# A change to a kernel

A Trainium2 kernel in raw Bass. Each change is traced through the code before it is run; then its result is given, and at the end why.

## The inputs

From the reference program:

~~~python
D_MODEL = 1024
BATCH = 1
SEQ = 128
DEPTH = 2
DEC_BATCH = 1
DEC_SEQ = 256
PAST_LEN = 128
GRID_W = 64
EPS = 1e-6
N_EVEN = (DEPTH + 1) // 2
N_ODD = DEPTH // 2
ML_HEADS = 4
ML_DK = 128
ML_DV = 128
ML_CHUNK = 64
MLA_HEADS = 8
MLA_Q_RANK = 384
MLA_KV_RANK = 256
MLA_NOPE = 64
MLA_ROPE = 32
MLA_V = 64
ATTN_BLOCK = 128
ROPE_BASE = 10000.0
SSD_HEADS = 8
SSD_P = 64
SSD_GROUPS = 2
SSD_N = 128
SSD_CHUNK = 64
GDN_HEADS = 4
GDN_DK = 128
GDN_DV = 128
GDN_CHUNK = 64
CONV_W = 5
MOE_GROUPS = 4
MOE_PER_GROUP = 8
MOE_EXPERTS = MOE_GROUPS * MOE_PER_GROUP
MOE_TOPK = 2
MOE_FF = 256
ML_W = ML_HEADS * ML_DK
MLA_OUT = MLA_HEADS * MLA_V
EVEN_SPLIT = [ML_W, ML_W, ML_HEADS * ML_DV, ML_HEADS * ML_DV, 2 * ML_HEADS, 2 * ML_HEADS,
              MLA_Q_RANK, MLA_KV_RANK, MLA_ROPE]
IN_EVEN = sum(EVEN_SPLIT)
OUT_EVEN = ML_HEADS * ML_DV + MLA_OUT
SSD_W = SSD_HEADS * SSD_P
SSD_BC = SSD_GROUPS * SSD_N
SSD_CONV_CH = SSD_W + 2 * SSD_BC
GDN_W = GDN_HEADS * GDN_DK
~~~

The reference program's inputs, by name, type and shape:

~~~text
x_prompt: float32 [1, 128, 1024]
x_sample: float32 [1, 256, 1024]
c: float32 [1, 1024]
cache_mla_kv: float32 [1, 1, 128, 256]
cache_mla_krope: float32 [1, 1, 128, 32]
state_mlstm_C: float32 [1, 1, 2, 4, 128, 128]
state_mlstm_n: float32 [1, 1, 2, 4, 128]
state_mlstm_m: float32 [1, 1, 2, 4]
state_ssd: float32 [1, 1, 2, 8, 64, 128]
state_gdn: float32 [1, 1, 2, 4, 128, 128]
c_ctx: float32 [1024]
ada_w: float32 [2, 1024, 6144]
ada_b: float32 [2, 6144]
norm_mix: float32 [2, 1024]
norm_ffn: float32 [2, 1024]
w_in_even: float32 [1, 1024, 2736]
ml_i_bias: float32 [1, 2, 4]
ml_f_bias: float32 [1, 2, 4]
ml_norm: float32 [1, 4, 128]
mla_q_norm: float32 [1, 384]
mla_w_uq: float32 [1, 384, 768]
mla_kv_norm: float32 [1, 256]
mla_w_ukv: float32 [1, 256, 1024]
w_out_even: float32 [1, 1024, 1024]
w_in_odd: float32 [1, 1024, 3616]
ssd_conv_w: float32 [1, 5, 1024]
ssd_conv_b: float32 [1, 1024]
ssd_dt_bias: float32 [1, 2, 8]
ssd_A_log: float32 [1, 2, 8]
ssd_D: float32 [1, 8]
ssd_norm: float32 [1, 512]
gdn_conv_w: float32 [1, 5, 1536]
gdn_conv_b: float32 [1, 1536]
gdn_dt_bias: float32 [1, 2, 4]
gdn_A_log: float32 [1, 2, 4]
gdn_norm: float32 [1, 128]
w_out_odd: float32 [1, 1024, 1024]
moe_w_group: float32 [2, 1024, 4]
moe_b_group: float32 [2, 4]
moe_w_expert: float32 [2, 1024, 32]
moe_b_expert: float32 [2, 32]
moe_w_gate: float32 [2, 32, 1024, 256]
moe_w_up: float32 [2, 32, 1024, 256]
moe_w_down: float32 [2, 32, 256, 1024]
norm_final: float32 [1024]
~~~

## The kernel

This version passes the check below. Parts that the changes do not touch are left out, as marked.

~~~python
from contextlib import ExitStack
import numpy as np
import concourse.bass as bass
from concourse import mybir
F32 = mybir.dt.float32
I32 = mybir.dt.int32
U32 = mybir.dt.uint32
ALU = mybir.AluOpType
ACT = mybir.ActivationFunctionType
AX = mybir.AxisListType.X
P = 128
D = 1024
KD = D // P
PROMPT, SAMPLE = 128, 256
T = PROMPT + SAMPLE
# ... lines 16 to 20 left out
Q_RANK, KV_RANK, NOPE, ROPE, MLA_H = 384, 256, 64, 32, 8
QK_DIM = NOPE + ROPE
# ... lines 23 to 32 left out
Z_S, XBC, DT, QKV, Z_G, GA = 0, 512, 1536, 1552, 3088, 3600
# ... lines 34 to 42 left out
HALF = EXPERTS // 2
DOUBLES = 2
AHEAD = 3
BUFFERS = 6
# ... lines 47 to 54 left out
BANKS = 8
RING = 3
SLOT = 4096
LANDING = RING
# ... lines 59 to 80 left out
FIRST_CONSTS = 2 * P
# ... lines 82 to 252 left out
def plan_weights():
# ... lines 254 to 257 left out
    items += [("even", n, last[n]) for n in (0, 1, 4, 2, 3, 5)]
# ... lines 259 to 261 left out
    items += [("odd", n, last[n]) for n in (3, 4, 7, 5, 1, 2, 0, 6)]
# ... lines 263 to 266 left out
def build(nc, a, o):
# ... lines 268 to 271 left out
    weight_at = {(w, what): n for n, (w, what, _) in enumerate(weights)}
    units = scan_units()
    es = ExitStack()
    with es:
        sems = {}
        def S(name):
            if name not in sems:
                sems[name] = es.enter_context(nc.semaphore(name))
            return sems[name]
        def sb(name, shape, dt=F32):
            return es.enter_context(nc.sbuf_tensor(name, shape, dt))
# ... lines 283 to 285 left out
        psum = es.enter_context(nc.psum_tensor("psum", [P, BANKS, 512], F32))
        full = [S(f"bank{b}_full") for b in range(BANKS)]
        free = [S(f"bank{b}_read") for b in range(BANKS)]
        def bank(*job):
            return psum[:, job_at[job] % BANKS, :]
        def computed(*job):
            n = job_at[job]
            return full[n % BANKS], n // BANKS + 1
        def taken(*job):
            n = job_at[job]
            return free[n % BANKS], n // BANKS + 1
# ... lines 297 to 336 left out
        ring = sb("ring", [P, RING, SLOT])
# ... lines 338 to 378 left out
        def carve(n, at=None):
            if at is None:
                at = used[0]
                used[0] += n
            assert at + n <= room, (at, n, room)
            used[1] = max(used[1], at + n)
            return arena[:, at:at + n]
# ... lines 386 to 389 left out
        ring_words = ring[:].rearrange("p r n -> p (r n)")
# ... lines 391 to 395 left out
        buffers[3] = (ring[:, 2, :].rearrange("p (w k f) -> p w k f", w=2, k=KD),
                      ring[:, 1, down_words:].rearrange("p (j d) -> p j d", j=2))
# ... lines 398 to 480 left out
        spin, sp, lg, cb, tot, ecb, etot, edif, ncb = (
            carve(72).rearrange("p (d c h) -> p d c h", d=2, c=TILES) for _ in range(9))
# ... lines 483 to 495 left out
        passing, lasting = (ring[:, 1, :], ring[:, 2, :]), (carve(4096), ring[:, 0, :])
# ... lines 497 to 508 left out
            return slice(BLOCK * h, BLOCK * h + BLOCK)
        def packed(ap):
            return ap[:, 0:4 * BLOCK]
        def on_diagonal(u):
            return heads(AT[u], 4)[:, :, 0:BLOCK]
        def crossing(u, h):
            at_ = P * h + BLOCK
            return AT[u][blocks[units[u][0]], at_:at_ + BLOCK]
        EB = [[passing[0][:, 512 * n:512 * n + 512] for n in two] for two in ((0, 1), (2, 3), (4, 0))]
        h0 = flat[:, TILES * 512:TILES * 512 + 1024].rearrange("p (d i n) -> p d i n", d=2, i=4)
        hflat = hT[:].rearrange("p k t -> p (k t)")
        gk = hflat[:, 0:1536].rearrange("p (c n) -> p c n", c=TILES)
        gv = hflat[:, 1536:3072].rearrange("p (c n) -> p c n", c=TILES)
        skip = flat[:, 0:TILES * 512].rearrange("p (c n) -> p c n", c=TILES)
        ysum = conv[:, 0:4, :].rearrange("p i t -> p (i t)")[:, 0:1536].rearrange("p (c n) -> p c n", c=TILES)
        ogsum = conv[:, 16:20, :].rearrange("p i t -> p (i t)")[:, 0:1536].rearrange("p (c n) -> p c n", c=TILES)
        def sm(at, n):
            return small[:, at:at + n]
        li = sm(0, 24).rearrange("p (d c h) -> p d c h", d=2, c=TILES)
        lf = sm(24, 24).rearrange("p (d c h) -> p d c h", d=2, c=TILES)
        tf = sm(48, 24).rearrange("p (d c h) -> p d c h", d=2, c=TILES)
        bcum = sm(72, 24).rearrange("p (d c h) -> p d c h", d=2, c=TILES)
        btot = sm(96, 24).rearrange("p (d c h) -> p d c h", d=2, c=TILES)
        rr = sm(120, 24).rearrange("p (d c h) -> p d c h", d=2, c=TILES)
        mst = sm(144, 16).rearrange("p (s d h) -> p s d h", s=2, d=2)
        emq, dec, wk, aexp, nmr = (sm(at_, 24).rearrange("p (q d h) -> p q d h", q=3, d=2) for at_ in (0, 24, 48, 160, 232))
        mx, mxa, den, den2 = (sm(at_, 8).rearrange("p (d h) -> p d h", d=2) for at_ in range(256, 288, 8))
        ms12 = sm(200, 12)
        ms3 = sm(212, 3)
        ms6 = sm(216, 3)
        nb, rs, rsi, nbm = (sm(at_, FLIGHT) for at_ in range(220, 232, FLIGHT))
        parts_at = mods_beside()
        block = es.enter_context(nc.Block())
        def every(eng):
            count = {}
            def done(ins, name):
                count[name] = count.get(name, 0) + 1
                ins.then_inc(S(name), 1)
                eng.wait_ge(S(name), count[name])
            def take(ins, *job):
                sem, n = taken(*job)
                ins.then_inc(sem, 1)
                eng.wait_ge(sem, n)
            return done, take
        def overflow_flag(eng, l):
            eng.wait_ge(S("flag"), l + 1)
            return eng.value_load(flag[0:1, l:l + 1], min_val=0, max_val=1)
        def overflow(eng, l):
            return eng.If(overflow_flag(eng, l))
        @block.sync
        def _(sp):
            sp.dma_start(cst[:, 0:FIRST_CONSTS], a["consts"][:, 0:FIRST_CONSTS]).then_inc(S("x_in"), 16)
            for c in range(TILES):
                src = a["x_prompt"][0] if c == 0 else a["x_sample"][0, (c - 1) * P:c * P, :]
                sp.dma_start(x_rows[:, c, :], src).then_inc(S("x_in"), 16)
            sp.dma_start(early[:], a["early"]).then_inc(S("early_in"), 16)
            ring_full = [S(f"ring{n}_full") for n in range(RING)]
            def load(n):
                kind, what, _ = weights[n]
                slot = landing if n == LANDING else ring[:, n % RING, :]
                arrived = S("landing_full") if n == LANDING else ring_full[n % RING]
                if (kind, what) == ("out", (1, 0)):
                    for u in (4, 5):
                        sp.wait_ge(*taken("Y1", u))
                if (kind, what) == ("out", (1, 1)):
                    for u in (4, 5):
                        sp.wait_ge(*computed("NU", u))
                if n > LANDING:
                    sp.wait_ge(*computed(*weights[n - RING][2]))
                if kind == "ada":
                    l, i, half = what
                    src = a["ada_w"][l].rearrange("(p k) n -> p k n", k=KD)[:, 4 * half:4 * half + 4, i * D:(i + 1) * D]
                    dst = slot.rearrange("p (k n) -> p k n", k=4)
                elif kind == "out":
                    l, half = what
                    w = a["w_out_even" if l == 0 else "w_out_odd"][0]
                    src = w.rearrange("(k p) n -> p k n", p=P)[:, :, 512 * half:512 * half + 512]
                    dst = slot.rearrange("p (k n) -> p k n", k=KD)
                elif kind == "even":
                    w = a["w_in_even"][0].rearrange("(p k) n -> p k n", k=KD)
# ... lines 589 to 594 stand in the diff
                    if what < 7:
                        n0, width = ODD_COLS[what]
                        src = w[:, :, n0:n0 + width]
                    else:
                        sp.dma_start(dst[:, :, 0:16], w[:, :, DT:DT + 16]).then_inc(ring_full[n % RING], 16)
                        src, dst = w[:, :, GA:GA + 16], dst[:, :, 16:32]
                sp.dma_start(dst, src).then_inc(arrived, 16)
            def expert_weights(l):
                return [a[n][l] for n in ("moe_w_gate", "moe_w_up", "moe_w_down")]
            kind_ = "gathered_"
            def gate_up_in(l, n, e, which=(0, 1)):
                if n >= BUFFERS:
                    sp.wait_ge(S(f"{kind_}gu_computed"), PAIRS * l + UNIT_OF[n - BUFFERS] + 1)
                arrived = S(f"{kind_}gu{n % BUFFERS}_in")
                for w in which:
                    src = expert_weights(l)[w][bass.ds(e, 1)].rearrange("e (p k) f -> p (e k) f", k=KD)
                    if n % BUFFERS != PATCHED:
                        sp.dma_start(buffers[n % BUFFERS][0][:, w], src).then_inc(arrived, 16)
                        continue
                    for k0, k1, at_ in patch_gu:
                        sp.dma_start(at_[:, w], src[:, k0:k1, :]).then_inc(arrived, 16)
            def down_in(l, n, e):
                if n >= BUFFERS:
                    sp.wait_ge(S(f"{kind_}y1_computed"), PAIRS * l + UNIT_OF[n - BUFFERS] + 1)
                arrived = S(f"{kind_}dn{n % BUFFERS}_in")
                src = expert_weights(l)[2][bass.ds(e, 1)].rearrange("e (p j) d -> p (e j) d", j=2)
                if n % BUFFERS != PATCHED:
                    sp.dma_start(buffers[n % BUFFERS][1], src).then_inc(arrived, 16)
                    return
                for j in range(2):
                    sp.dma_start(patch_down[j], src[:, j, :]).then_inc(arrived, 16)
            def fixed(n):
                return HALF * (n % 2) + n // 2
            def known(u):
                which = sorted(set(UNITS[u]))
                return [(n, fixed(n)) for n in which]
            def chosen(l, u):
                which = sorted(set(UNITS[u]))
                at = [n - 2 * AHEAD if u < AHEAD + DOUBLES else DOUBLES + HALF * (n % 2) + u - DOUBLES for n in which]
                return [(n, sp.value_load(expert_id[0:1, l, e:e + 1], min_val=0, max_val=EXPERTS - 1)) for n, e in zip(which, at)]
            def dense_experts(l):
                wg, wu, wd = expert_weights(l)
                kind = f"dense{l}_"
                def load_expert(e):
                    for w, m in ((0, wg), (1, wu)):
                        sp.dma_start(dense_gu[:, w], m[bass.ds(e, 1)].rearrange("e (p k) f -> p (e k) f", k=KD))\
                          .then_inc(S(f"{kind}gu_in"), 16)
                    return lambda: sp.dma_start(dense_dn, wd[bass.ds(e, 1)].rearrange("e (p j) d -> p (e j) d", j=2))\
                        .then_inc(S(f"{kind}dn_in"), 16)
                load_expert(0)()
                with sp.Fori(1, EXPERTS) as e:
                    sp.wait_ge(S(f"{kind}gu_computed"), e * 2)
                    down = load_expert(e)
                    sp.wait_ge(S(f"{kind}y_computed"), e * 6)
                    down()
            def moe(l):
                sp.wait_ge(*taken("mod", l, 3))
                with nc.allow_non_contiguous_dma(reason="one column per slice"):
                    for j in range(2):
                        sp.dma_start(shift_dram[l][j].rearrange("k p -> p k"), modT[:, l, 3, :, j]).then_inc(S("shift_out"), 16)
                if l == 0:
                    sp.wait_ge(*taken("pv", TILES - 1, MLA_H // 2 - 1))
                    sp.wait_ge(S("even_out"), 80)
                else:
                    sp.wait_ge(*computed("mT", 7))
                    sp.wait_ge(S("odd_out"), 64)
                sp.wait_ge(S("shift_out"), 32 * (l + 1))
                for j in range(2):
                    sp.dma_start(shift_rows[j], shift_dram[l][j].rearrange("k p -> (k p)").partition_broadcast(P))\
                        .then_inc(S("shift_in"), 16)
                for n, e in known(0):
                    gate_up_in(l, n, e)
                for n, e in known(0):
                    down_in(l, n, e)
                patched, in_wide = UNITS[2]
                gate_up_in(l, patched, fixed(patched))
                sooner, later = UNITS[1][::-1] if l == 0 else UNITS[1]
                gate_up_in(l, sooner, fixed(sooner))
                if l == 0:
                    sp.wait_ge(*computed("o", l, 3))
# ... lines 675 to 716 left out
                for c in range(TILES):
                    for w in range(2):
                        at = w * T + c * P
                        sp.dma_start(ysel[w][:, c], y_dram[l][at:at + P, :]).then_inc(S(f"chosen{c}_in"), 16)
            n_even = weight_at[("odd", 3)]
            for n in range(n_even):
                load(n)
                if n == 2 * MODS_FIRST:
                    sp.dma_start(cst[:, FIRST_CONSTS:], a["consts"][:, FIRST_CONSTS:]).then_inc(S("tables_in"), 16)
# ... lines 726 to 732 left out
        def _(pool):
            count = [0]
            def small_load(dst, src):
                pool.dma_start(dst, src).then_inc(S("small_in"), 16)
# ... lines 737 to 739 left out
            with nc.allow_non_contiguous_dma(reason="small vectors"):
# ... lines 741 to 790 left out
                        if n >= 2:
                            scatter(n - 2)
                    scatter(PAIRS - 2)
                pool.wait_ge(*taken("tb", 0))
                pool.dma_start(o["krope"][0, 0], tail[:, 0, KPE0:KPE0 + ROPE]).then_inc(S("even_out"), 16)
                for u in range(2):
                    for half in range(2):
                        pool.wait_ge(*taken("CU", u, half))
                for d in range(2):
                    pool.dma_start(o["C"][0, 0, d].rearrange("h k v -> k h v"),
                                   mlC[:, 0, d, :, 0:P]).then_inc(S("even_out"), 16)
                pool.dma_start(o["m"][0, 0].rearrange("d h -> (d h)").unsqueeze(0),
                               mst[0:1, 0, :, :].rearrange("p d h -> p (d h)")).then_inc(S("even_out"), 16)
                pool.wait_ge(S("even_norms"), 1)
                pool.dma_start(o["kv"][0, 0], ckn[:, 0, :]).then_inc(S("even_out"), 16)
                gathered(0)
                pool.wait_ge(*x_ready(2))
                pool.dma_start(gssd, along(a["ssd_norm"][0])).then_inc(S("odd_in"), 16)
                pool.dma_start(ggdn, along(a["gdn_norm"][0])).then_inc(S("odd_in"), 16)
                pool.wait_ge(S("l2_done"), 1)
                for d in range(2):
                    pool.dma_start(h0[:, d], a["state_ssd"][0, 0, d].rearrange("(i g) q n -> (g q) i n", g=2))\
                        .then_inc(S("odd_in"), 16)
                pool.wait_ge(S("conv_tile"), CONV_TILES)
                for d in range(2):
                    pool.dma_start(Sg[:, 1, d, :].rearrange("p (h v) -> p h v", h=4),
                                   a["state_gdn"][0, 0, d].rearrange("h k v -> k h v")).then_inc(S("gdn_in"), 16)
                pool.wait_ge(*taken("tx", TILES - 1))
                for c in range(TILES):
                    ins = nc.gpsimd.tensor_tensor(heads(skip[:, c, :], 8), heads(xN[:, c, :], 8),
                                                  bc(dskip[:], 2, [P, 8, SSD_P]), ALU.mult)
                ins.then_inc(S("skip"), 1)
                pool.wait_ge(S("odd_in"), 64)
                pool.wait_ge(*taken("zg", TILES - 1))
                gate = zg.rearrange("p c (h n) -> p (c h) n", h=4)
                nc.gpsimd.tensor_tensor(gate, gate, bc(ggdn, 1, [P, 12, P]), ALU.mult).then_inc(S("gate_gain"), 1)
                for d in range(2):
                    pool.dma_start(o["n"][0, 0, d].rearrange("h k -> k h"), n_out[:, d]).then_inc(S("even_out"), 16)
                for d in range(2):
                    pool.wait_ge(*taken("SU", d))
                    pool.dma_start(o["gdn"][0, 0, d].rearrange("h k v -> k h v"),
                                   Sg[:, 0, d, :].rearrange("p (h v) -> p h v", h=4)).then_inc(S("odd_out"), 16)
                    pool.wait_ge(*taken("hT", d))
                    pool.dma_start(o["ssd"][0, 0, d].rearrange("(i g) q n -> (g q) i n", g=2),
                                   hsO[:, d, :].rearrange("p (i n) -> p i n", i=4)).then_inc(S("odd_out"), 16)
                gathered(1)
                pool.wait_ge(S("gathered_turned"), turns(1, PAIRS - 2))
                pool.dma_start(final_row, along(a["norm_final"])).then_inc(S("final_gain_in"), 16)
                for c in range(TILES):
                    pool.wait_ge(S("y_rows"), 2 * (c + 1))
                    dst = o["yp"][0] if c == 0 else o["ys"][0, (c - 1) * P:c * P, :]
                    pool.dma_start(dst, mix[:].rearrange("p k t -> p (k t)")[:, c * D:(c + 1) * D]).then_inc(S("out"), 16)
                pool.wait_ge(S("odd_out"), 64)
                pool.wait_ge(S("out"), 16 * TILES)
                pool.wait_ge(S("even_out"), 112)
        SMALL = 16 * build.n_small
        @block.tensor
        def _(pe):
            at = [0]
            mm = nc.tensor.matmul
            def issue(*job):
                assert jobs[at[0]] == job, (jobs[at[0]], job)
                n = at[0]
                at[0] += 1
                if n >= BANKS:
                    pe.wait_ge(free[n % BANKS], n // BANKS)
                return psum[:, n % BANKS, :]
            def keep_busy(out, n):
                width = out.shape[-1]
                for _ in range(n):
                    mm(out, ident, cst[:, 0:width], start=True, stop=True)
            def ready(ins, *job):
                n = job_at[job] if job else at[0] - 1
                ins.then_inc(full[n % BANKS], 1)
            ring_count = [0] * RING
            ring_at = [0]
            def weight(kind, what):
                n = ring_at[0]
                assert weights[n][0:2] == (kind, what), (weights[n], kind, what)
                ring_at[0] += 1
# ... lines 871 to 879 stand in the diff
                for k in range(n):
                    if first_of == 0:
                        pe.wait_ge(S("h_even" if k % 2 == 0 else "h_odd"), k // 2 + 1)
                    elif first_of is not None:
                        pe.wait_ge(S("h"), k + 1)
                    ins = mm(out, lhs(k), rhs(k), start=(k == 0), stop=(k == n - 1))
                return ins
            def tok(c):
                return slice(c * P, (c + 1) * P)
            pe.wait_ge(S("x_in"), 16 * (TILES + 1))
            for k in range(KD):
                b = issue("xt", k)
                for c in range(TILES):
                    ins = nc.tensor.transpose(b[:, tok(c)], x_rows[:, c, k::KD], ident)
                ready(ins)
            def modulate(name, l, i):
                if name == "mod_rows":
                    b = issue(name, l, i)
                    for k in range(KD):
# ... lines 899 to 905 stand in the diff
                            ins = mm(b[at_:at_ + 32, 0:256], sil[:, k, :], w[:, k % 4, cols],
                                     start=(k == 0), stop=(k == KD - 1), tile_position=(0, at_))
                    ready(ins)
                else:
                    b = issue(name, l, i)
                    pe.wait_ge(*taken("mod_rows", l, i))
                    for r in range(2):
                        ins = nc.tensor.transpose(b[:, r * P:(r + 1) * P], mod_rows[:, r * P:(r + 1) * P], ident)
                    ready(ins)
            def beside(*job):
                for one in parts_at.get(job, []):
                    modulate(*one)
            def norm(n):
                b = issue("ss", n)
                for k in range(KD):
                    pe.wait_ge(S("squares"), KD * (n // 2) + k + 1)
                    if n == 0:
                        ins = mm(b[:, 0:T], ones, hT[:, k, :], start=(k == 0), stop=(k == KD - 1))
                        continue
                    for c in range(TILES):
                        ins = mm(b[:, c:c + 1], hT[:, k, tok(c)], ones[:, 0:1], start=(k + c == 0),
                                 stop=(k + c == KD + TILES - 2))
                ready(ins)
                if n:
                    b = issue("rs", n)
                    pe.wait_ge(S("token_scale"), 2)
                    for c in range(TILES):
                        ins = nc.tensor.transpose(b[:, tok(c)], rs_col[:, c:c + 1].to_broadcast([P, P]), ident)
                    ready(ins)
            norm(0)
            pe.wait_ge(S("silu_c"), 1)
            for l, i in MOD_PARTS[:MODS_FIRST]:
                modulate("mod_rows", l, i)
                modulate("mod", l, i)
            for n, name in ((0, "qT"), (1, "kT")):
# ... lines 941 to 946 stand in the diff
                for h in range(4):
                    ins = nc.tensor.transpose(b[:, tok(h)], col(h).to_broadcast([P, P]), ident)
                ready(ins)
            def four(b, lhs, rhs):
                for h in range(4):
                    ins = mm(b[:, tok(h)], lhs(h), rhs(h), start=True, stop=True)
                ready(ins)
            def two_heads(b, half, lhs, rhs):
                for n in range(2):
                    ins = mm(b[:, n * (P + 1):(n + 1) * (P + 1)], lhs(2 * half + n), rhs(2 * half + n), start=True, stop=True)
                ready(ins)
            def cumulate(n, lf_, tri, width):
                pe.wait_ge(S("log_decay"), n + 1)
                b = issue("cum", n)
                for d in range(2):
                    mm(b[:, d * width:(d + 1) * width], tri[d], lf_[:, d].rearrange("p c h -> p (c h)"),
                       start=True, stop=True)
                ready(mm(b[:, 2 * width:4 * width], ones, lf_.rearrange("p d c h -> p (d c h)"), start=True, stop=True))
            def even_rows(name, c, w, width=512):
                b = issue(name, c)
                ready(contract(b[:, 0:width], lambda k: hT[:, k, tok(c)], lambda k: w[:, k, 0:width], KD))
            def maxima(pair):
                pe.wait_ge(S("r"), 1)
                for u in (2 * pair, 2 * pair + 1):
                    d, c = units[u]
                    spread(issue("R", u), lambda h: rr[:, d, c, h:h + 1])
            def stabilisers(pair):
                pe.wait_ge(S("neg_m"), pair + 1)
                for u in (2 * pair, 2 * pair + 1):
                    d = units[u][0]
                    spread(issue("MR", u), lambda h: nmr[:, pair, d, h:h + 1])
            w = wview(weight("even", 4))
            for c in range(TILES):
                even_rows("ta", c, w)
            w = wview(weight("even", 2))
            even_rows("vN", 0, w)
            pe.wait_ge(S("small_in"), SMALL)
            pe.wait_ge(S("tables_in"), 16)
            b = issue("cols")
            ready(nc.tensor.transpose(b[:, 0:P], rows, ident))
            cumulate(0, lf, cum01, 12)
            even_rows("vN", 1, w)
            maxima(0)
            even_rows("vN", 2, w)
            stabilisers(0)
            maxima(1)
            pe.wait_ge(*taken("kT", 3))
            for c in range(TILES):
                b = issue("kN", c)
                for h in range(4):
                    ins = nc.tensor.transpose(b[:, tok(h)], kT[:, h, tok(c)], ident)
                ready(ins)
            w = wview(weight("even", 3))
            even_rows("oN", 0, w)
            stabilisers(1)
            maxima(2)
            even_rows("oN", 1, w)
            stabilisers(2)
            even_rows("oN", 2, w)
            w = wview(weight("even", 5))
            for c in range(TILES):
                even_rows("tb", c, w, IN_EVEN - 5 * 512)
            for pair in range(3):
                two = [(u, *units[u]) for u in (2 * pair, 2 * pair + 1)]
                sequence, moves_on = pair > 0, pair < 2
                for u, d, c in two[:1 + sequence]:
                    four(issue("SK", u), lambda h: kT[:, h, tok(c)], lambda h: qT[:, h, tok(c)])
                beside("N1", 2 * pair, 0)
                pe.wait_ge(*taken("vN", 2))
                for u, d, c in two:
                    for half in range(2):
                        b = issue("N1", u, half)
                        pe.wait_ge(*taken("SK", u if sequence else 0))
                        two_heads(b, half, lambda h: ST[d][:, tok(h)], lambda h: vN[:, c, h, :])
                if sequence:
                    for u, d, c in two:
                        for half in range(2):
                            b = issue("N2", u, half)
                            if pair == 1:
                                pe.wait_ge(S("n_start"), 1)
# ... lines 1027 to 1035 left out
            for n, src in enumerate((tail[:, 0], None, tail[:, 1], tail[:, 2])):
                src = kpin[:, 0:QK_DIM] if src is None else src[:, KPE0 - NOPE:KPE0 + ROPE]
                ins = nc.tensor.transpose(b[0:QK_DIM, tok(n)], src, ident)
# ... lines 1039 to 1046 left out
            for k in range(2):
                b = issue("kvT", k)
                for n, src in enumerate((ckn[:, 0], kvpast, ckn[:, 1], ckn[:, 2])):
                    ins = nc.tensor.transpose(b[:, tok(n)], src[:, tok(k)], ident)
# ... lines 1051 to 1133 left out
            def project_out(l):
# ... lines 1135 to 1157 left out
                for src, last in ((rB, False), (squares_ffn[(KD - 1) % 2], True)):
# ... lines 1159 to 1162 left out
                    for c in range(TILES):
                        ins = mm(b[:, c:c + 1], src[:, tok(c)], ones[:, 0:1], start=(not last and c == 0),
# ... lines 1165 to 1167 left out
            def ranks(l):
                b = issue("ct", l)
                keep_busy(b, 1)
# ... lines 1171 to 1180 left out
            def first_rows(l):
                for half in range(2):
                    b = issue("h0", l, half)
                    if half == 0:
                        keep_busy(b, 2)
# ... lines 1186 to 1207 left out
            def clear_banks(which):
                for n in range(at[0] - BANKS, at[0]):
                    if n % BANKS in which:
                        pe.wait_ge(free[n % BANKS], n // BANKS + 1)
            def gathered(l):
                kind = "gathered_"
                def turn(q):
# ... lines 1215 to 1217 left out
                    for k in range(KD):
                        ins = nc.tensor.transpose(psum[:, k // 4, tok(k % 4)], hrow[q % 2][:, tok(k)], ident)
                    ins.then_inc(S(f"{kind}turned"), 1)
                def gate_up(q):
# ... lines 1222 to 1230 left out
                    for k in range(KD):
                        for h in range(2):
                            half = slice(CAP * h, CAP * h + CAP)
                            ins = mm(psum[half, 2 + s, :].rearrange("p (w f) -> p w f", w=2), hg[s][:, k, half],
# ... lines 1235 to 1237 left out
                def turn_act(q):
# ... lines 1239 to 1241 left out
                    for j in range(2):
                        ins = nc.tensor.transpose(psum[:, 4, tok(j)], act_n[q % 2][:, j::2], ident)
                    ins.then_inc(S(f"{kind}act_turned"), 1)
                def down(q):
# ... lines 1246 to 1249 left out
                    for n, name in ((0, "ya"), (1, "yb")):
                        if q:
                            pe.wait_ge(S(kind + name), PAIRS * l + q)
                        for j in range(2):
                            for h in range(2):
                                half = slice(CAP * h, CAP * h + CAP)
                                ins = mm(psum[half, 5 + n, :], act_s[s][:, j, half],
# ... lines 1257 to 1274 left out
                keep_busy(psum[:, 7, :], 3)
# ... lines 1276 to 1280 left out
            def dense(l):
# ... lines 1282 to 1285 left out
                for c in range(TILES):
                    ins = mm(psum[:, 7, tok(c)], rs_col[:, c:c + 1].to_broadcast([P, P]), ident, start=True, stop=True)
                ins.then_inc(S(f"{kind}turned"), 1)
                pe.wait_ge(S(f"{kind}h"), 1)
                with pe.Fori(0, EXPERTS) as e:
                    pe.wait_ge(S(f"{kind}gu_in"), e * 32 + 32)
                    for j in range(2):
                        pe.wait_ge(S(f"{kind}act"), e * 2 + (j + 1))
                        for w in range(2):
                            ins = contract(psum[:, 2 * j + w, 0:T], lambda k: dense_gu[:, w, k, j::2],
# ... lines 1296 to 1299 left out
                    for q in range(6):
                        c, half = q // 2, q % 2
                        pe.wait_ge(S(f"{kind}y_taken"), e * 6 + (q + 1))
                        ins = contract(psum[:, 4 + q % 3, :], lambda j: actT[:, j, tok(c)],
# ... lines 1304 to 1306 left out
                for m in range(KD):
                    for c in range(TILES):
                        ins = nc.tensor.transpose(psum[:, m, tok(c)], yacc[:, c, m::KD], ident)
# ... lines 1310 to 1335 left out
            for n, i in enumerate(CONV_ORDER):
                if n == 8:
                    w = wview(weight("odd", 7))
# ... lines 1339 to 1356 left out
                if i % 4 == 0:
                    w = wview(weight("odd", 1 + i // 4))
                b = issue("xb", i)
                if n == 0:
                    keep_busy(b, 1)
# ... lines 1362 to 1375 left out
            def turned_blocks(b, src):
                in_blocks(b, src, lambda half, h: ident[half, half])
# ... lines 1378 to 1381 left out
            for name, n in (("zs", 0), ("zg", 6)):
                w = wview(weight("odd", n))
# ... lines 1384 to 1404 left out
            for pair in range(3):
# ... lines 1406 to 1409 left out
                def solve(b, u, d, c, half, after=False):
                    src = Rg[d] if sequence or after else gv[:, c, :]
                    for h in range(4):
                        ins = mm(b[half, tok(h)], XT[u][half, ofs(h)], src[half, tok(h)], start=True, stop=True,
# ... lines 1414 to 1522 left out
            for f in range(8):
                b = issue("mT", f)
                src = ysum if f < 4 else ogsum
                pe.wait_ge(S("odd_rows"), 1 if f < 4 else f - 2)
                for c in range(TILES):
                    ins = nc.tensor.transpose(b[:, tok(c)], src[:, c, tok(f % 4)], ident)
# ... lines 1529 to 1540 left out
            assert at[0] == len(jobs)
        @block.scalar
        def _(act):
# ... lines 1544 to 1704 left out
            def gathered(l):
                kind = "gathered_"
                def copy_turned(q):
# ... lines 1708 to 1710 left out
                    fn(hg[q % 2].rearrange("p (w k) s -> p w (k s)", w=2), psum[:, 0:2, :], ACT.Copy)\
# ... lines 1712 to 1715 left out
                def silu(q):
# ... lines 1717 to 1719 left out
                    fn(sgs, psum[:, 2 + q % 2, 0:FF], ACT.Silu).then_inc(S(f"{kind}silu"), 1)
                def first_columns(q):
# ... lines 1722 to 1726 left out
                    fn(yrow[q % 2][:, 0:512], psum[:, 5, :], ACT.Copy, scale=share[:, q:q + 1]).then_inc(S(f"{kind}ya"), 1)
# ... lines 1728 to 1738 left out
            def dense(l):
                with act.Fori(0, EXPERTS) as e:
                    for j in range(2):
                        act.wait_ge(S(f"dense{l}_gu_computed"), e * 2 + (j + 1))
                        fn(sg[:, j, :], psum[:, 2 * j, 0:T], ACT.Silu).then_inc(S(f"dense{l}_silu"), 1)
# ... lines 1744 to 1794 left out
            def gate_rows(name, dst, c):
                act.wait_ge(*computed(name, c))
                take(fn(dst[:, c, :], bank(name, c), ACT.Silu), name, c)
# ... lines 1798 to 1814 left out
            for c in range(TILES):
                for name, dst in (("tk", gk), ("tv", gv)):
                    act.wait_ge(*computed(name, c))
                    take(fn(dst[:, c, :], bank(name, c), ACT.Copy), name, c)
# ... lines 1819 to 1882 left out
        def _(dve):
# ... lines 1884 to 2010 left out
            for pair in range(3):
# ... lines 2012 to 2041 left out
                for u, d, c in two:
                    first = (d, c) in ((0, 0), (0, 1), (1, 2))
                    dst = hsum[:, c, :] if first else num[d]
                    if sequence:
                        o_(tt(heads(dst, 4), carried[d][:, :, 0:P], b4(den2[:, d]), ALU.mult))
                    else:
                        for half in range(2):
                            both = slice(2 * half, 2 * half + 2)
                            take(tt(heads(dst, 4)[:, both], two_of(bank("N1", u, half))[:, :, 0:P],
# ... lines 2051 to 2140 left out
            def router(l):
# ... lines 2142 to 2153 left out
                def first_max(dst, top, src, n, sc):
                    rk = rank[:, EXPERTS - n:EXPERTS]
                    o_(v.tensor_reduce(col(top), src, AX, ALU.max))
                    o_(tt(dst, src, col(top, n), ALU.is_equal))
                    o_(tt(dst, dst, bc(rk, 1, [P, TILES, n]), ALU.mult))
                    o_(v.tensor_reduce(col(sc), dst, AX, ALU.max))
                    o_(tt(dst, dst, col(sc, n), ALU.is_equal))
# ... lines 2161 to 2266 left out
            def gathered(l):
                kind = "gathered_"
                def act_products(q):
# ... lines 2270 to 2272 left out
                    tt(act_n[q % 2], sgs, psum[:, 2 + q % 2, FF:2 * FF], ALU.mult).then_inc(S(f"{kind}act"), 1)
                def copy_acts(q):
# ... lines 2275 to 2277 left out
                    v.tensor_copy(act_s[q % 2].rearrange("p j s -> p (j s)"), psum[:, 4, 0:2 * P])\
                        .then_inc(S(f"{kind}acts"), 1)
                def last_columns_of(q):
# ... lines 2281 to 2283 left out
                    ts(yrow[q % 2][:, 512:D], psum[:, 6, :], share[:, q:q + 1], None, ALU.mult).then_inc(S(f"{kind}yb"), 1)
# ... lines 2285 to 2302 left out
            def dense(l):
# ... lines 2304 to 2306 left out
                for k in range(KD):
                    for j, t0, t1 in SEGS:
                        done(stt(hT[:, k, t0:t1], xT[:, k, t0:t1], amp[:, l, 1, k, j:j + 1], psum[:, 7, t0:t1],
# ... lines 2310 to 2316 left out
                with dve.Fori(0, EXPERTS) as e:
                    for j in range(2):
                        dve.wait_ge(S(f"{kind}silu"), e * 2 + (j + 1))
                        tt(actT[:, j, :], sg[:, j, :], psum[:, 2 * j + 1, 0:T], ALU.mult)\
                            .then_inc(S(f"{kind}act"), 1)
                    for q in range(6):
                        c, half = q // 2, slice(q % 2 * 512, q % 2 * 512 + 512)
                        dve.wait_ge(S(f"{kind}y_computed"), e * 6 + (q + 1))
                        stt(yacc[:, c, half], psum[:, 4 + q % 3, :], comb[:, c, bass.ds(e, 1)],
# ... lines 2326 to 2328 left out
                for m in range(KD):
                    for j, t0, t1 in SEGS:
                        ins = stt(xT[:, m, t0:t1], psum[:, m, t0:t1], modT[:, l, 5, m, j:j + 1], xT[:, m, t0:t1],
# ... lines 2332 to 2370 left out
            for n, i in enumerate(CONV_ORDER):
                if n == 9:
                    dve.wait_ge(*taken("dg"))
                    for d in range(2):
                        for lo, n, src in ((0, 8, dg[:, :, 8 * d:8 * d + 8]), (8, 4, dg[:, :, 16 + 4 * d:20 + 4 * d])):
                            o_(tt(spin[:, d, :, lo:lo + n], src, bc(bias_o[:, d, lo:lo + n], 1, [P, TILES, n]), ALU.add))
# ... lines 2377 to 2442 left out
            for c in range(TILES):
                for name, dst, n in (("tx", xN, 512), ("tB", BN, 256)):
                    dve.wait_ge(*computed(name, c))
                    take(v.tensor_copy(dst[:, c, :], bank(name, c)[:, 0:n]), name, c)
# ... lines 2447 to 2450 left out
            for pair in range(3):
# ... lines 2452 to 2455 left out
                def carried_out(u, d, c):
                    og = ogsum[:, c, :]
                    dve.wait_ge(*computed("O2", u))
                    dst = og if first(d, c) else y2[d]
                    take(tt(heads(dst, 4), heads(bank("O2", u), 4), b4(ecb[:, d, c, 8:12]), ALU.mult), "O2", u)
# ... lines 2461 to 2578 left out
            for c in range(TILES):
                dve.wait_ge(S("final_roots"), c + 1)
                o_(v.reciprocal(rs_col[:, c:c + 1], rs_col[:, c:c + 1]))
                for half in range(2):
                    part = slice(4 * half, 4 * half + 4)
                    dst = mix[:].rearrange("p k t -> p (k t)")[:, c * D:(c + 1) * D]\
                        .rearrange("p (q k) -> p k q", k=KD)[:, part, :]
                    stt(dst, heads(bank("fin", c, half), 4), rs_col[:, c:c + 1], final_gain[:, part, :],
# ... lines 2587 to 2616 left out
~~~

## The check

Each version is built for the chip and then run in the instruction-level simulator with its race detector on. The run must end, and the outputs must be finite and agree with the reference within bounds. A version can fail by a data race, a semaphore race, a deadlock, NaN or inf, wrong values, a read of memory that it has not written, or a refusal by the build. The simulator fills memory that was never written with NaN and refuses most reads of bytes that still belong to an earlier tile. The race detector takes semaphore waits and drains, with what follows from them, as order. Queue order serves between TensorE's matmuls and transposes, except in the row-tile case below; on another engine it does not order a compute instruction's write after an earlier compute instruction's read, whatever the distance. It also counts as data races, when nothing orders them, two engines on one PSUM bank and 32-partition quadrant, reads included; two matmuls from different row tiles of one tiling mode into one bank and quadrant; and two Pool instructions in which different Q7 cores both read or both write the same 16 partitions, the cores being counted from each operand's start partition. A wait on an engine's compute instruction covers its earlier compute instructions. Most reads of SBUF or PSUM bytes last written under another tensor's name are refused, padding included.

## Change 1, to the kernel above

~~~diff
--- before.py
+++ after.py
@@ -589,6 +589,9 @@
                     n0, n1 = what * 512, min(what * 512 + 512, IN_EVEN)
                     src = w[:, :, n0:n1]
                     dst = slot.rearrange("p (k n) -> p k n", k=KD)[:, :, 0:n1 - n0]
+                    if what == 0:
+                        sp.dma_start(dst[:, :, 0:256], src[:, :, 0:256]).then_inc(arrived, 16)
+                        src, dst = src[:, :, 256:512], dst[:, :, 256:512]
                 else:
                     w = a["w_in_odd"][0].rearrange("(p k) n -> p k n", k=KD)
                     dst = slot.rearrange("p (k n) -> p k n", k=KD)
@@ -871,9 +874,12 @@
                 if n == LANDING:
                     pe.wait_ge(S("landing_full"), 16)
                     return landing
-                ring_count[n % RING] += 32 if (kind, what) == ("odd", 7) else 16
+                ring_count[n % RING] += 32 if (kind, what) in (("odd", 7), ("even", 0)) else 16
+                pe.wait_ge(S(f"ring{n % RING}_full"), ring_count[n % RING] - (16 if (kind, what) == ("even", 0) else 0))
+                return ring[:, n % RING, :]
+            def second_half(kind, what):
+                n = weight_at[(kind, what)]
                 pe.wait_ge(S(f"ring{n % RING}_full"), ring_count[n % RING])
-                return ring[:, n % RING, :]
             def wview(slot):
                 return slot.rearrange("p (k n) -> p k n", k=KD)
             def contract(out, lhs, rhs, n, first_of=None):
@@ -899,7 +905,7 @@
                         if k % 4 == 0:
                             if k and (l, i) == MOD_PARTS[MODS_FIRST - 1]:
                                 pe.wait_ge(free[at[0] % BANKS], at[0] // BANKS)
-                                keep_busy(psum[:, at[0] % BANKS, 0:FIRST_CONSTS], 5)
+                                keep_busy(psum[:, at[0] % BANKS, 0:FIRST_CONSTS], 10)
                             w = weight("ada", (l, i, k // 4)).rearrange("p (k n) -> p k n", k=4)
                         for quarter in range(4):
                             at_, cols = 32 * quarter, slice(256 * quarter, 256 * quarter + 256)
@@ -941,6 +947,10 @@
                 w = wview(weight("even", n))
                 for h in range(4):
                     b = issue(name, h)
+                    if (n, h) == (0, 0):
+                        keep_busy(b[:, 0:FIRST_CONSTS], 3)
+                    if (n, h) == (0, 2):
+                        second_half("even", 0)
                     ready(contract(b[:, 0:T], lambda k: w[:, k, h * P:(h + 1) * P], lambda k: hT[:, k, :], KD,
                                    first_of=0 if (n, h) == (0, 0) else None))
             def spread(b, col):
~~~

### Trace

1. The diff has five places.
 - `load`, even branch: for `what == 0` one transfer becomes two. Columns 0:256 and 256:512 of the ring slot both increment `arrived` by 16.
 - `weight`: the count for `("even", 0)` becomes 32, and its wait is 16 below that count. A new `second_half` waits for the whole count on `ring{n % RING}_full`.
 - `modulate`: `keep_busy` on `psum[:, at[0] % BANKS, 0:FIRST_CONSTS]` goes from 5 to 10 matmuls.
 - The q/k loop, first addition: `keep_busy(b[:, 0:FIRST_CONSTS], 3)` at (0, 0).
 - The q/k loop, second addition: `second_half("even", 0)` at (0, 2).

2. Shapes of the split load. The slot has SLOT = 4096 words, viewed as [128, 8, 512]. For `what == 0`, `n0, n1 = 0, 512`, so `dst` is [128, 8, 512]. The first transfer moves [128, 8, 256] to [128, 8, 256]; then `src` and `dst` are rebound to columns 256:512 and the common line `sp.dma_start(dst, src).then_inc(arrived, 16)` moves the rest. The halves are disjoint and together cover the slot. Dim 0 is the 128 partitions on both sides and each run is 1024 contiguous bytes. Both transfers are legal and leave no unwritten column.

3. Which semaphore is `arrived`? It is `landing_full` only for n == LANDING = 3. The loader issues the tables when `n == 2 * MODS_FIRST`, and the tensor queue consumes two "ada" weights per part for the first MODS_FIRST parts before `weight("even", 0)`. The assertion in `weight` holds list and consumption together, so even 0 has index 2 * MODS_FIRST, an even number, never 3. `arrived` is therefore a `ring_full` entry, the same one that `weight` names.

4. Reuse of the slot before the load. `sp.wait_ge(*computed(*weights[n - RING][2]))` comes before both new transfers, because it stands ahead of the `kind` branches. With n above 3 it runs, and the tensor engine's last reader of the old contents is done. For the slot's next tenant, the wait names the last job of even 0. The printed loop consumes all four qT heads from that slot, but the plan lines that set `last` are left out; the change does not touch them. The overwrite stays ordered.

5. Count arithmetic. Let the slot's count before even 0 be c, a multiple of 16. `ring_count` becomes c + 32, and the first wait is for c + 16. Heads 0 and 1 then read `w[:, k, 0:128]` and `w[:, k, 128:256]`, the first transfer's columns. Before head 2, `second_half` waits for c + 32; no other `weight` call runs between, so the entry has not moved. Heads 2 and 3 read columns 256:512 after that. Later tenants add 16 (32 for `("odd", 7)`) to c + 32, which equals the increments posted. In totals, the counts agree and no wait is unreachable.

6. Does c + 16 prove that the first transfer landed? The two transfers are issued one after the other by the sync queue:
 `sp.dma_start(dst[:, :, 0:256], src[:, :, 0:256]).then_inc(arrived, 16)`
 `sp.dma_start(dst, src).then_inc(arrived, 16)`
 Between them there is no wait, so both are in flight and both raise the same semaphore from c to c + 32.
 Per the Trainium skill's DMA page (Bandwidth & Descriptors), a transfer's 16 is made of separate engine completions, one per participating engine, completion is not FIFO per issuing engine, and two in-flight DMAs sharing a semaphore can let a wait pass before the earlier one has fully landed.
 A concrete case: 128 partitions give k = 16. Fifteen engines finish the first transfer, giving c + 15, and one of them finishes its share of the second, giving c + 16. The wait is met while the sixteenth engine's eight partitions of columns 0:256 are still old or in transit. Head 0's matmuls then read them.

7. Is there another line that orders head 0 behind the first transfer? In `contract` with `first_of=0`, each k waits on `h_even` or `h_odd`. Those follow the normalised activations and say nothing about the ring slot. The `keep_busy` matmuls add time but no order. The sync engine never waits on the first half before sending the second. Nothing closes it: different increments can meet the intermediate wait.

8. Do other waits in the printed code share this form, as a comparison? `("odd", 7)` also sends two transfers to one semaphore, but it is awaited at the full 32 added together. `x_in` is awaited at 16 * (TILES + 1), the sum of the constants and all tiles. The dense loop waits at `e * 32 + 32` after both transfers, and the next pair is sent only after `gu_computed`. In each, the value needs every increment that can be in flight. The new c + 16 differs: it is a partial value with 32 pending. These places explain why the old form is sound and do not rescue the new one.

9. The longer `keep_busy` in `modulate`. It is preceded by `pe.wait_ge(free[at[0] % BANKS], at[0] // BANKS)`, so the next bank's previous reader is finished. Ten matmuls with start and stop write 256 columns, within a 512-column bank. They read `ident` and `cst[:, 0:256]`, whose load is covered by the earlier `x_in` wait. The bank's next job overwrites with its own start flag. Harmless in value.

10. The new `keep_busy(b[:, 0:256], 3)`. `issue("qT", 0)` has waited on the bank's `free` semaphore. The three matmuls precede the real group on the same engine, and the group's k = 0 matmul has `start=True` over columns 0:384, so the junk is replaced. `ready` is attached only to the real group's last matmul, so no reader sees the bank early. No fault here.

11. Forecast. Bounds, banks, final counts and liveness hold. The flaw is the intermediate wait c + 16 on a semaphore raised by two unordered transfers, present on every build of this code since the second is always issued without a wait. Stale weights are only possible on some schedules, and the read they would harm follows from the same wait. The semaphore race is expected to be met first.

Verdict before the run: it fails with a semaphore race (chance of passing: 7 in 100).

### Result

The version failed with a semaphore race.

~~~text
SemaphoreRace: PE (I-1822) waits for semaphore $119 ring1_full >= 32, which can be met by SP (I-62) (incremented it to 32) and also by SP (I-63) (incremented it to 48): on hardware the wait may pass after either.
~~~

## Trying a fix

Step 6 found this fault. Its c is 16 here: PE's wait `ring1_full >= 32` can be met by I-62 (reaching 32) or I-63 (reaching 48), the two halves of `("even", 0)`. The second half needs its own semaphore; `("odd", 7)` already awaits its full count.

~~~diff
--- before.py
+++ after.py
@@ -593,4 +593,5 @@
                         sp.dma_start(dst[:, :, 0:256], src[:, :, 0:256]).then_inc(arrived, 16)
                         src, dst = src[:, :, 256:512], dst[:, :, 256:512]
+                        arrived = S("even_late_in")
                 else:
                     w = a["w_in_odd"][0].rearrange("(p k) n -> p k n", k=KD)
@@ -875,10 +876,7 @@
                     pe.wait_ge(S("landing_full"), 16)
                     return landing
-                ring_count[n % RING] += 32 if (kind, what) in (("odd", 7), ("even", 0)) else 16
-                pe.wait_ge(S(f"ring{n % RING}_full"), ring_count[n % RING] - (16 if (kind, what) == ("even", 0) else 0))
+                ring_count[n % RING] += 32 if (kind, what) == ("odd", 7) else 16
+                pe.wait_ge(S(f"ring{n % RING}_full"), ring_count[n % RING])
                 return ring[:, n % RING, :]
-            def second_half(kind, what):
-                n = weight_at[(kind, what)]
-                pe.wait_ge(S(f"ring{n % RING}_full"), ring_count[n % RING])
             def wview(slot):
                 return slot.rearrange("p (k n) -> p k n", k=KD)
@@ -951,5 +949,5 @@
                         keep_busy(b[:, 0:FIRST_CONSTS], 3)
                     if (n, h) == (0, 2):
-                        second_half("even", 0)
+                        pe.wait_ge(S("even_late_in"), 16)
                     ready(contract(b[:, 0:T], lambda k: w[:, k, h * P:(h + 1) * P], lambda k: hT[:, k, :], KD,
                                    first_of=0 if (n, h) == (0, 0) else None))
~~~

`ring1_full` now gets only the first half's 16, so 32 means that half has landed. `even_late_in` has one producer and reaches 16 before heads 2 and 3 read columns 256:512. Later tenants of the slot add 16 (32 for `("odd", 7)`) to 32 on both sides, and they likely still wait for the last qT head. The risks are one more semaphore against the limit, with the kernel's total not printed, and a fault hidden behind the first. Both look small. Chance of passing: 92 in 100.

The patched version passed the check.

The run confirms that one semaphore per half removes the race and that the build accepts the extra one; the patched version was not run on a chip. The patch cures the fault: the wait before head 0 needs all of the first half's increments, and head 2 waits for the second half alone. The split and the longer and the new `keep_busy` runs stay, though no run tested them alone. No order is added between the two transfers, and no other printed place needs mending. The forecast's later tenants rest on the left-out `last` lines, as its "likely" says.

## Why change 1 failed

The deciding rule is in the Trainium skill's DMA page (Bandwidth & Descriptors): two DMAs in flight on one semaphore can let an intermediate wait pass before the earlier one has landed. Before the change, even 0 was one transfer and the tensor engine waited for its whole 16.

A chip would be exposed too. That page reports partitions of a landed chunk read stale in this pattern, so head 0 could take old weights; not run here.

The trace in hindsight. Steps 5 and 6 decided it and hold: the wait at c + 16 with 32 pending, and 15 + 1 completions able to meet it. Step 7 rightly found that the `h_even` and `h_odd` waits order nothing about the slot. Step 4 named the left-out `last` lines and rested no fault on them. Steps 9 and 10 cleared the longer and the new `keep_busy` runs, and the patched version passed with both in place.

To carry over. When one load is split so that a reader can start on the first part, check whether both transfers raise the same semaphore unordered: a wait for the partial count does not say which one landed. The partial wait is sound if the second transfer is ordered after that wait or after the first transfer's increments; to keep both in flight and start on the first part, give each part its own semaphore.
